# A change to a kernel

A Trainium2 kernel in raw Bass. Each change is traced through the code before it is run; then its result is given, and at the end why.

## The inputs

From the reference program:

~~~python
D_MODEL = 1024
BATCH = 1
SEQ = 512
DEPTH = 2
GRID_W = 64
CTX_LEN = 256
EPS = 1e-6
POOL_WINDOWS = (2, 4, 8, 16)
POOL_GROUPS = len(POOL_WINDOWS)
POOL_GROUP_DIM = D_MODEL // 8
POOL_WIDTH = POOL_GROUPS * POOL_GROUP_DIM
SGU_HEADS = 4
SGU_HEAD_DIM = D_MODEL // 8
SGU_WIDTH = SGU_HEADS * SGU_HEAD_DIM
CHUNK = 128
AB_IN = 2 * POOL_WIDTH + 3 * SGU_WIDTH
AB_MIX = POOL_WIDTH + SGU_WIDTH
FNET_HEADS = 4
FNET_HEAD_DIM = D_MODEL // 8
FNET_WIDTH = FNET_HEADS * FNET_HEAD_DIM
MLA_HEADS = 8
QK_NOPE = 64
QK_ROPE = 32
V_DIM = 64
Q_LORA = D_MODEL // 4
KV_LORA = D_MODEL // 8
MLA_WIDTH = MLA_HEADS * V_DIM
CD_IN = 2 * FNET_WIDTH + Q_LORA + KV_LORA + QK_ROPE + MLA_WIDTH
CD_MIX = FNET_WIDTH + MLA_WIDTH
ROPE_AXIS = QK_ROPE // 2
ROPE_BASE = 10000.0
Q_BLOCK = 128
ALPHA = (2 * DEPTH) ** 0.25
BETA = (8 * DEPTH) ** -0.25
N_EVEN = (DEPTH + 1) // 2
N_ODD = DEPTH // 2
DEPTH_2 = 1
MEM_LEN = 256
NEG_INF = -1e30
CONV_WIDTH = 512
CONV_KERNEL = 31
NSA_HEADS = 8
def setup_inputs(seed=0):
    out = dict(first_inputs(seed))
    for name, value in second_inputs(seed + 1).items():
        if name != "x":
            out[name + "_2"] = value
    return out
def setup_inputs(seed=0):
    import zlib
    import numpy as np
    out = dict(_drawn_inputs(seed))
    spreads = {}
    factors = {'ctx': 8.0,
     'c_ctx': 8.0,
     'ab_b_mod': 8.0,
     'ab_pool_scale': 8.0,
     'ab_sgu_b': 8.0,
     'ab_ln_b': 5.016,
     'cd_b_mod': 8.0,
     'cd_q_norm': 8.0,
     'cd_kv_norm': 8.0,
     'cd_w_q_up': 8.0,
     'cd_w_kv_up': 4.739,
     'cd_ln_b': 4.885,
     'mix_norm_g_2': 6.101,
     'conv_dw_b_2': 3.562,
     'conv_ln_g_2': 6.211,
     'conv_ln_b_2': 7.481,
     'cmp_pos_2': 8.0,
     'cmp_b1_2': 8.0,
     'cmp_b2_2': 8.0,
     'mem_q_norm_g_2': 8.0,
     'mem_kv_norm_g_2': 8.0,
     'peer_norm_g_2': 8.0,
     'peer_w_q_2': 4.14,
     'peer_sub_keys_2': 4.157,
     'peer_u_2': 4.603,
     'peer_v_2': 4.144,
     'final_norm_g_2': 2.823}
    for name, (base, spread) in spreads.items():
        noise = np.random.default_rng([zlib.crc32(name.encode()), seed]).standard_normal(out[name].shape)
        drawn = base * np.exp(spread * noise) if base else spread * noise
        out[name] = __import__('jax').numpy.asarray(drawn.astype(out[name].dtype))
    for name, factor in factors.items():
        out[name] = (out[name] * factor).astype(out[name].dtype)
    return out
~~~

## The kernel

This version passes the check below. Parts that the changes do not touch are left out, as marked.

~~~python
import numpy as np
import concourse.bass as bass
from concourse import mybir
from contextlib import ExitStack
D, L, LC, P = 1024, 512, 256, 128
T = L + LC
KC = D // P
EPS = 1e-6
ALPHA = 4 ** 0.25
NEG = -1e30
SEGS = [(0, L), (L, LC)]
POOL_WINDOWS = (2, 4, 8, 16)
# ... lines 13 to 19 left out
HL = L // 2
# ... lines 21 to 63 left out
class Jobs:
# ... lines 65 to 67 left out
    def take(self, bank):
        self.uses[bank] += 1
        return bank, self.uses[bank]
    def turn(self, n, avoid=()):
        out = []
        for _ in range(n):
            while self.next in avoid:
                self.next = (self.next + 1) % 8
            out.append(self.take(self.next))
# ... lines 77 to 80 left out
def build(nc, a, out):
# ... lines 82 to 88 left out
    with ctx:
# ... lines 90 to 92 left out
        arena = ctx.enter_context(nc.sbuf_tensor("arena", [P, 195 * KB + 64], fp32))
# ... lines 94 to 100 left out
        def area(kb, *shape, dt=None):
            n = int(np.prod(shape))
            v = arena[:, int(kb * KB):int(kb * KB) + n]
            if dt is not None:
                v = v.bitcast(dt)
            if len(shape) == 2:
                v = v.rearrange("p (a b) -> p a b", b=shape[1])
            elif len(shape) == 3:
                v = v.rearrange("p (a b c) -> p a b c", b=shape[1], c=shape[2])
            elif len(shape) == 4:
                v = v.rearrange("p (a b c d) -> p a b c d", b=shape[1], c=shape[2], d=shape[3])
            return v
# ... lines 113 to 124 left out
        X = area(48, KC, T)
        H = area(72, KC, T)
        SQ = H
        A_tok = area(96, 6, 512)
        V_tok = area(108, 6, 512)
        GA = area(120, 4, T)
        GB = area(132, 4, T)
        MIX1 = area(120, 8, T)
        U1 = area(144, 4, T)
# ... lines 134 to 137 left out
        RS1 = area(170, T)
        D1 = area(72, 4, T)
        SUM1 = area(144, T)
        SUM2 = area(96, L)
        MODR_AB = area(144, 2 * D)
        MODR_GATE = area(191, D)
        MODR_CD = area(96, 3 * D)
        KT = area(96, HEADS, T)
        QT = area(120, HEADS, L)
# ... lines 147 to 154 stand in the diff
        MIX2 = area(148, 8, L)
        CQ = area(164, 2, L)
        CKV = area(168, T)
        KR = area(173, T)
        DFTC = area(176, 256)
        WQUP = area(177, 2, 768)
        WKVUP = area(183, D)
        ROPE = area(187, 2, L)
        RTMP = area(191, L)
        NEWTON = ctx.enter_context(nc.sbuf_tensor("newton", [P, 1024], fp32))
        PB = area(80, 2, T)
# ... lines 166 to 172 stand in the diff
        QR = area(104, 4, L)
        KC2 = area(112, 2, 2, L)
        KS = area(120, L)
        KW = area(122, L)
        VSW = area(124, 4, 256)
        CMPW1 = area(128, 2, 16, P)
        UC = area(144, 4, L + TAPS - 1)
        CA = area(153, 4, L)
        CACC = area(161, 4, L)
# ... lines 182 to 205 left out
        MEMT = X[:, :, L:T]
# ... lines 207 to 209 left out
        HM = area(72, 2, KC, HL)
        SQA = area(72, KC, HL)
        RSM2 = area(120, L)
        RSA = area(169, HL)
        MQ = area(96, 2, KC, HL)
        MO = MQ
        MP = area(160, 2, 2, LC)
        MPT = area(164, 2, 2, HL)
        RSM = area(192, LC)
        HA = area(96, KC, HL)
        HB = area(104, KC, HL)
        XB = area(112, KC, HL)
# ... lines 222 to 227 left out
        PQ = area(168, 4, HL)
        S4 = area(172, 4, 256)
        SQB = area(32, 4, HL)
        SUMA = area(168, HL)
        SUMB = area(36, HL)
        VARB = area(37, HL)
        TMPB = area(38, HL)
        RSB = area(39, HL)
# ... lines 236 to 295 left out
        names = """w_used small_loaded inputs_loaded const_ready fold_ready dve_step cond_ready mod_ab_ready mod_cd_ready
            h1_dve h1_act x_scaled sgu_stats sgu_var sgu_sqrt vn_ready ug_ready ab_const_loaded residual
            centered squared rstd_ready scaled norm_ready h_ready fft_const_loaded mla_const_loaded
# ... lines 299 to 303 left out
        S = {n: sem(n) for n in names}
        row_full = [sem(f"row_full{i}") for i in range(len(ROW_KB))]
        def bank(j, n=512, lo=0, p0=0, p1=P):
            return psum[p0:p1, j[0] * 512 + lo:j[0] * 512 + lo + n]
# ... lines 308 to 312 left out
        def full(eng, j):
            eng.wait_ge(bank_full[j[0]], j[1])
        def freed(ins, j):
            ins.then_inc(bank_free[j[0]], 1)
# ... lines 317 to 322 left out
        J = Jobs()
# ... lines 324 to 341 left out
        j_ln_ab = [mean_ab, J.turn(1, means)]
        j_part_ab += J.turn(1, means)
        j_ln_ab[1] += J.turn(1, means)
# ... lines 345 to 354 left out
        j_dft2 = J.turn(4)
        j_fnet = J.turn(4)
# ... lines 357 to 368 left out
        for i in range(N1):
            j_s1[i] = J.take(2 * (i % 2))
            j_pt1[i] = J.take(4)
            if i % 8 == 0:
                j_o1[i // 8] = J.take(6 + (i // 8) % 2)
# ... lines 374 to 404 left out
        for jj in range(4):
            j_o2[jj] = J.take(6 + jj % 2)
            j_cs[jj] = J.take(5)
            j_cpt[jj] = J.take(5)
        j_ln_cv_var = J.take(5)
        for i in range(64):
            j_s2[i] = J.take(i % 2)
            j_pt2[i] = J.take(3 + i % 2)
        j_mk += [J.take(2) for _ in range(4)]
        j_mv = [J.take(2)]
        j_ln_cv = [[J.take(2)], [j_ln_cv_var]]
        j_mv += [J.take(2)]
        J.align()
        j_rms_mq = J.turn(1)
        j_out2 = J.turn(8, [j_rms_mq[0][0]])
        j_mv += J.turn(2)
        j_mq = [[J.take(6 + c % 2) for c in range(8)]]
        j_mq.append([J.take(6 + c % 2) for c in range(4)])
        j_s3 = [[J.take(h % 2) for h in range(4)]]
        j_pt3 = [[J.take(2 + h % 2) for h in range(4)]]
        j_o3 = [[J.take(4 + h % 2) for h in range(4)]]
# ... lines 426 to 436 stand in the diff
        for hp in range(2, HEADS2):
            j_pq.append(J.take(4))
            j_sc.append(J.take(4))
        j_s3.append([J.take(5) for _ in range(4)])
        j_pt3.append([J.take(6) for _ in range(4)])
        j_o3.append([J.take(7) for _ in range(4)])
        j_mo.append([J.take(5 + c % 2) for c in range(8)])
        j_rms_pe.append(J.take(7))
        j_tx.append([J.take(k) for k in (5, 6, 5, 6)])
        j_th.append([J.take(k) for k in (7, 5, 6, 7)])
# ... lines 447 to 452 left out
        def _(sp):
# ... lines 454 to 456 left out
            def load(b, slot):
                sp.dma_start(slots[slot].rearrange("p a k m -> p (a k m)"), a["weights"][b, :, :])\
                  .then_inc(w_full[slot], 16)
# ... lines 460 to 464 left out
            for b in range(N_RING):
# ... lines 466 to 471 left out
                load(b, BLOCK_SLOT[b])
# ... lines 473 to 485 left out
        def _(pe):
# ... lines 487 to 555 left out
            for half in range(2):
                w = weights("ab_in", half)
                for t in range(6):
# ... lines 559 to 562 left out
                    for k in range(KC):
                        if (half, t) == (0, 0):
                            pe.wait_ge(S["h1_dve"], k + 1)
                        ins = mm(bank(j), H[:, k, t * P:(t + 1) * P], w[:, :, k, :], start=(k == 0), stop=(k == KC - 1))
                    done(ins, j)
                release_block(j)
            for b in range(3):
                w = weights("ab_in", 2 + b)
                for c in range(4):
                    for s, (lo, n) in enumerate(SEGS):
                        feat(j_ab_feat[8 * b + 2 * c + s], w[:, c, :, :], H, lo, n)
# ... lines 574 to 609 left out
            chunk_sum(j_ln_ab[0][0], SUM1[:, 0:L], L, 15)
            chunk_sum(j_ln_ab[0][1], SUM1[:, L:T], LC, 16)
# ... lines 612 to 615 left out
            norm_total(j_ln_ab[1][0], j_part_ab[0], L)
            norm_parts(j_part_ab[1], SQ, L, LC, KC, S["squared"], KC)
            norm_total(j_ln_ab[1][1], j_part_ab[1], LC)
            w = weights("cd_in", 0)
            for c in range(2):
                feat(j_cq[c], w[:, c, :, :], H, 0, L, ready=0 if c == 0 else None)
            for s, (lo, n) in enumerate(SEGS):
                if s == 1:
                    pe.wait_ge(S["h_ready"], 16)
                feat(j_ckv[s], w[:, 2, :, :], H, lo, n)
                feat(j_kr[s], w[:, 3, :, :], H, lo, n, m=32)
            release_block(j_kr[1])
            for b, jobs in ((1, j_fin), (2, j_fg), (3, j_dg)):
                w = weights("cd_in", b)
                for c in range(4):
                    feat(jobs[c], w[:, c, :, :], H, 0, L)
# ... lines 632 to 640 left out
            for s, (lo, n) in enumerate(SEGS):
                claim(pe, j_lora[1 + s])
                done(mm(bank(j_lora[1 + s], n), ones[:, :], LSQ[:, lo:lo + n], start=True, stop=True), j_lora[1 + s])
            pe.wait_ge(S["fft_const_loaded"], 48)
            read_out(pe, j_fin)
            for t in range(4):
                for hp in range(2):
                    j = j_dft1[2 * t + hp]
                    claim(pe, j)
                    for q in range(2):
                        ins = mm(bank(j, 256, 256 * q), F_IN[:, 2 * hp + q, t * P:(t + 1) * P], DFTC[:, :],
                                 start=True, stop=True)
                    done(ins, j)
            read_out(pe, j_dft1)
            for h in range(4):
# ... lines 656 to 669 stand in the diff
            claim(pe, j_krr[0])
            done(mm(bank(j_krr[0], L, p1=32), RROT[0:32, 0:32], KR[0:32, 0:L], start=True, stop=True), j_krr[0])
            pe.wait_ge(S["lora_ready"], 4)
            def rotary_partner(h):
                read_out(pe, [j_qup[h]])
                claim(pe, j_qrr[h])
                done(mm(bank(j_qrr[h], p0=64, p1=96), RROT[64:96, 0:32], QT[64:96, h, :], start=True, stop=True), j_qrr[h])
            for h in range(8):
                claim(pe, j_qup[h])
# ... lines 679 to 693 left out
            def scores1(i):
# ... lines 695 to 701 left out
                done(mm(bank(j, 256, 512), QT[0:QK, h, qt * P:(qt + 1) * P], KT[0:QK, h, 512:T], start=True, stop=True), j)
# ... lines 703 to 737 left out
            read_out(pe, j_fnet + j_o1)
# ... lines 739 to 769 left out
            for b, jobs in ((0, j_ca), (1, j_cb), (2, j_q2), (3, j_k2)):
                w = weights("in2", b)
                for c in range(4):
                    feat(jobs[c], w[:, c, :, :], H, 0, L, ready=16 if (b, c) == (0, 0) else None)
                release_block(jobs[3])
            w = weights("in2", 4)
            for t in range(4):
                if t == 2:
                    read_out(pe, j_q2 + j_k2)
                    for c in range(4):
                        claim(pe, j_qr2[c])
                        done(mm(bank(j_qr2[c]), RMAT[:, :], QN[:, c, :], start=True, stop=True), j_qr2[c])
                    for c, src in enumerate((KS, KW)):
                        claim(pe, j_kr2[c])
                        done(mm(bank(j_kr2[c]), RMAT[:, :], src[:, :], start=True, stop=True), j_kr2[c])
# ... lines 785 to 791 stand in the diff
                j = j_hid[kv]
                claim(pe, j)
                for lp in range(16):
                    src = KC2[:, kv, :, 2 * lp:2 * lp + 16 * (N_CMP - 1) + 1:16]
                    ins = mm(bank(j, 2 * N_CMP), CMPW1[:, kv, lp, :], src, start=(lp == 0), stop=(lp == 15))
                done(ins, j)
            read_out(pe, j_hid)
            claim(pe, j_kct[0])
            for g in range(2):
                ins = mm(bank(j_kct[0], N_CMP, p0=64 * g, p1=64 * g + 64), CMPW2[:, 0, :], HD[:, 0, N_CMP * g:N_CMP * (g + 1)],
# ... lines 802 to 933 left out
            def memory_queries(s, c):
                w = weights("mem_q", c // 4)
                j = j_mq[s][c]
                claim(pe, j)
                for k in range(KC):
                    if c == 0:
                        pe.wait_ge(S["h_ready"], 24 + 8 * s + k + 1)
                    ins = mm(bank(j, HL), w[:, c % 4, k, :], HM[:, s, k, :], start=(k == 0), stop=(k == KC - 1))
                done(ins, j)
                if s == 1 and c % 4 == 3:
                    release_block(j)
            def scores3(s, h):
                j = j_s3[s][h]
                claim(pe, j)
                read_out(pe, j_mq[s][2 * h:2 * h + 2])
# ... lines 949 to 953 left out
            def transpose3(s, h):
# ... lines 955 to 957 left out
                for kt in range(2):
                    for qt in range(2):
                        ins = nc.tensor.transpose(bank(j, P, kt * HL + qt * P), MP[:, h % 2, qt, kt * P:(kt + 1) * P], ident[:, :])
                done(ins, j)
            def values3(s, h):
# ... lines 963 to 965 left out
                for c in range(2):
                    for kt in range(2):
                        ins = mm(bank(j, HL, HL * c), MV[:, kt, h * 256 + c * P:h * 256 + (c + 1) * P], MPT[:, h % 2, kt, :],
                                 start=(kt == 0), stop=(kt == 1))
                done(ins, j)
            for c in range(5):
                memory_queries(0, c)
            scores3(0, 0)
            memory_queries(0, 5)
            scores3(0, 1)
            memory_queries(0, 6)
            transpose3(0, 0)
            memory_queries(0, 7)
            transpose3(0, 1)
            values3(0, 0)
            memory_queries(1, 0)
            scores3(0, 2)
            memory_queries(1, 1)
# ... lines 984 to 986 left out
            memory_queries(1, 2)
            transpose3(0, 3)
            values3(0, 2)
            memory_queries(1, 3)
            values3(0, 3)
            def mem_o_step(s, first, last):
                for n in range(first, last):
# ... lines 994 to 996 left out
                    if k == 0:
                        claim(pe, j)
                    if c == 0 and k % 2 == 0:
                        read_out(pe, [j_o3[s][k // 2]])
                    ins = mm(bank(j, HL), w[:, c % 4, k, :], MO[:, s, k, :], start=(k == 0), stop=(k == KC - 1))
                    if k == KC - 1:
                        done(ins, j)
                        if s == 1 and c % 4 == 3:
                            pe.wait_ge(bank_full[j[0]], j[1])
# ... lines 1006 to 1011 stand in the diff
                    ins = nc.tensor.transpose(bank(job, P, m * P), src[:, m0 + m, t * P:(t + 1) * P], ident[:, :])
                done(ins, job)
            def query_steps(hp, first, last):
                s, m = hp // 8, hp // 2
                pe.wait_ge(S["pq_full"], 16 * (m + 1))
                j = j_pq[hp]
                for n in range(first, last):
                    p, k = divmod(n, KC)
                    if n == 0:
# ... lines 1021 to 1023 left out
                    ins = mm(bank(j, HL, HL * p), PQW[:, 2 * (hp % 2) + p, k, :], (HA, HB)[s][:, k, :], start=(k == 0), stop=(k == KC - 1))
# ... lines 1025 to 1059 left out
            def second_half(b):
# ... lines 1061 to 1070 left out
                if b == e + 4:
                    chunk_sum(j_rms_pe[1], SUMB[:, :], HL, 48)
# ... lines 1073 to 1097 left out
                done(ins, j)
            first_queries(0, 0)
            first_queries(0, 1)
            first_queries(1, 0)
            pe.wait_ge(S["subk_loaded"], 16)
            first_scores(0)
            first_queries(1, 1)
            token_major(j_tx[0][0], X, 0, 0)
            first_scores(1)
            for m in range(1, 4):
# ... lines 1108 to 1114 stand in the diff
            for n in range(ITEMS):
                for q, b in enumerate(ITEM_BATCHES[n]):
                    weighted_rows(b)
                    if n % 2 == 0 and n // 2 + 2 < HEADS2:
                        query_steps(n // 2 + 2, 2 * q, 2 * q + 2)
                    if n % 2 == 1 and q == 2 and n // 2 + 2 < HEADS2:
                        key_scores(n // 2 + 2)
                    second_half(b)
        @block.scalar
        def _(act):
            fn = nc.scalar.activation
            def copy_out(j, dst, n=512, func=ACT.Copy, p0=0, p1=P, free=True, lo=0):
                full(act, j)
                ins = fn(dst, bank(j, n, lo, p0, p1), func)
                if free:
                    freed(ins, j)
# ... lines 1131 to 1142 left out
            for k in range(KC):
                fn(H[:, k, L:T], X[:, k, L:T], ACT.Identity, bias=mod_ab[:, k, 1:2], scale=mod_ab[:, 8 + k, 1:2])\
# ... lines 1145 to 1178 left out
            full(act, j_ln_ab[1][0])
            part_out(j_part_ab[1], LC)
            root(j_ln_ab[1][0], RS1[:, 0:L], L)
            act.wait_ge(S["mod_cd_ready"], 1)
            def modulated(s, lo, n):
                for k in range(KC):
                    act.wait_ge(S["scaled"], KC * s + k + 1)
                    fn(H[:, k, lo:lo + n], X[:, k, lo:lo + n], ACT.Identity, bias=fold_b[:, k, s:s + 1],
                       scale=fold_g[:, k, s:s + 1]).then_inc(S["h_ready"], 1)
            modulated(0, 0, L)
            root(j_ln_ab[1][1], RS1[:, L:T], LC)
# ... lines 1190 to 1198 left out
            fn(LSQ[:, :], CKV[:, :], ACT.Square).then_inc(S["lora_sq"], 1)
# ... lines 1200 to 1204 left out
            part_out(j_part_mem[0], LC)
            for jobs, dst in ((j_fg, FG), (j_dg, DG)):
                for c in range(4):
                    copy_out(jobs[c], dst[:, c, :], func=ACT.Silu)
            root(j_rms_mem[0], RSM[:, :], LC)
            root(j_lora[0], RSQ[:, :], L)
            root(j_lora[1], RSKV[:, 0:L], L)
            root(j_lora[2], RSKV[:, L:T], LC)
            for n in range(8):
# ... lines 1214 to 1220 stand in the diff
            for hp in range(4):
                for s, (lo, n) in enumerate(SEGS):
                    copy_out(j_kup[2 * hp + s], KT[0:64, 2 * hp, lo:lo + n], n, p1=64, free=False)
                    copy_out(j_kup[2 * hp + s], KT[0:64, 2 * hp + 1, lo:lo + n], n, p0=64, p1=P)
            for t in range(6):
                copy_out(j_vup[t], VT[:, t, :])
            def soft_exp(i, buf, n, scale, j):
                act.wait_ge(S["p_max"], i + 1)
                ins = fn(buf, bank(j, n), ACT.Exp, bias=nmx[:, i % 8:i % 8 + 1], scale=scale,
                         accum_out=rsum[:, i % 8:i % 8 + 1])
                freed(ins, j)
# ... lines 1232 to 1238 left out
            for i in range(N1 + 1):
                if i < N1:
                    after(i, j_pt1)
                    soft_exp(i, PB[:, i % 2, :], T, QK ** -0.5, j_s1[i])
                if i >= 1:
                    pt_out(0, i - 1, j_pt1[i - 1], PTB[(i - 1) % 4][:, :], T, ring=4)
# ... lines 1245 to 1277 left out
            for kv in range(2):
                read_out(act, [j_pos[kv]])
                full(act, j_hid[kv])
                freed(fn(HD[:, kv, 0:2 * N_CMP], bank(j_hid[kv], 2 * N_CMP), ACT.Gelu_apprx_tanh,
# ... lines 1282 to 1284 left out
            freed(fn(KCT[:, 0:N_CMP], bank(j_kct[0], N_CMP), ACT.Identity, bias=vc("cmp_b2")), j_kct[0])
# ... lines 1286 to 1341 left out
            def memory_queries_out(s, c):
                copy_out(j_mq[s][c], MQ[:, s, c, :], HL)
            def exp3(s, h):
# ... lines 1345 to 1350 left out
                freed(ins, j)
            def transposed3(s, h):
                copy_out(j_pt3[s][h], MPT[:, h % 2, :, :].rearrange("p a b -> p (a b)"))
            def values_out(s, h):
                j = j_o3[s][h]
                full(act, j)
                freed(fn(MO[:, s, 2 * h:2 * h + 2, :], bank(j).rearrange("p (a b) -> p a b", a=2), ACT.Copy), j)
            for c in range(5):
                memory_queries_out(0, c)
            exp3(0, 0)
            memory_queries_out(0, 5)
            exp3(0, 1)
            memory_queries_out(0, 6)
            transposed3(0, 0)
            memory_queries_out(0, 7)
            transposed3(0, 1)
            values_out(0, 0)
            memory_queries_out(1, 0)
            exp3(0, 2)
            memory_queries_out(1, 1)
            exp3(0, 3)
            transposed3(0, 2)
            values_out(0, 1)
            memory_queries_out(1, 2)
            transposed3(0, 3)
            values_out(0, 2)
            memory_queries_out(1, 3)
            values_out(0, 3)
            for k in range(KC):
# ... lines 1380 to 1385 stand in the diff
                if hp >= 2:
                    act.wait_ge(S["select_step"], (2 * (hp - 2) + 1) * SELECT_STEPS + 1)
                copy_out(j_sc[hp], S4[:, 2 * (hp % 2):2 * (hp % 2) + 2, :].rearrange("p a b -> p (a b)"))
            def topk_exp(n):
                act.wait_ge(S["topk_max"], n + 1)
                fn(gexp[:, :], best[:, :], ACT.Exp, bias=nbest[:, :], accum_out=gsum[:, :]).then_inc(S["topk_exp"], 1)
            def activate(b):
                rows_ = BATCHES[b]
                act.wait_ge(S["u_dotted"], rows_[-1] + 1)
                x = DOTS[:, rows_[0]:rows_[-1] + 1]
# ... lines 1396 to 1434 left out
            def first_query_out(t):
                full(act, j_pq0[t])
                freed(fn(PQ[:, 0:2, t * P:(t + 1) * P], bank(j_pq0[t], 2 * P).rearrange("p (a b) -> p a b", a=2), ACT.Copy), j_pq0[t])
            first_query_out(0)
            copy_out(j_sc0[0], S4[:, 0, :], 256)
            first_query_out(1)
            copy_out(j_tx[0][0], HTT[0][:, 0:512])
            copy_out(j_sc0[1], S4[:, 1, :], 256)
            for m in range(1, 4):
                copy_out(j_tx[0][m], HTT[m // 2][:, 512 * (m % 2):512 * (m % 2) + 512])
# ... lines 1445 to 1451 stand in the diff
            query_out(1)
            scores_out(1)
            for n in range(ITEMS):
                for q, b in enumerate(ITEM_BATCHES[n]):
                    if (n, q) == (20, 0):
                        for t in range(2):
                            square(t)
                        roots(0, 2)
                    activate(b)
# ... lines 1461 to 1487 left out
        def _(dve):
# ... lines 1489 to 1505 left out
            def modulation_sums(job, bias, dst, first, n):
# ... lines 1507 to 1509 left out
                freed(ins, job)
# ... lines 1511 to 1516 left out
            link(v.reduce_sum(sel[:, :], ident[:, :].rearrange("p (q s) -> p s q", s=32)[:, 0:2, :], axis=AX))
# ... lines 1518 to 1521 left out
            for k in range(KC):
                v.tensor_scalar(H[:, k, 0:L], X[:, k, 0:L], mod_ab[:, 8 + k, 0:1], mod_ab[:, k, 0:1], ALU.mult, ALU.add)\
# ... lines 1524 to 1541 left out
            for c in range(4):
                for s, (lo, n) in enumerate(SEGS):
                    j = j_ab_feat[8 + 2 * c + s]
                    full(dve, j)
                    freed(v.tensor_copy(U1[:, c, lo:lo + n], bank(j, n)), j)
            for i in range(8):
# ... lines 1548 to 1551 left out
                freed(v.tensor_copy(D1[:, g, lo:lo + n], bank(j, n)), j)
            read_out(dve, j_ab_feat[0:8])
            for i in range(8):
# ... lines 1555 to 1558 left out
                freed(v.scalar_tensor_tensor(out=GA[:, g, lo:lo + n], in0=bank(j, n), scalar=vc("pool_scale", g),
# ... lines 1560 to 1567 left out
            for i in range(8):
# ... lines 1569 to 1573 left out
                freed(v.tensor_tensor(GB[:, h, lo:lo + n], bank(j, n), GB[:, h, lo:lo + n], ALU.mult), j)
# ... lines 1575 to 1588 left out
            for c in range(8):
                for s, (lo, n) in enumerate(SEGS):
                    j = j_ab_out[2 * c + s]
                    full(dve, j)
                    freed(v.scalar_tensor_tensor(out=X[:, c, lo:lo + n], in0=bank(j, n), scalar=mod_ab[:, 16 + c, s:s + 1],
# ... lines 1594 to 1597 left out
            def center(j, buf, lo, n, kc, size):
# ... lines 1599 to 1605 left out
                freed(v.tensor_copy(spare_col[:, :], bank(j, 1)), j)
            def variance(j, size, n):
                full(dve, j)
                freed(v.tensor_scalar(NEWTON[:, 0:n], bank(j, n), 1.0 / size, EPS, ALU.mult, ALU.add), j)
# ... lines 1610 to 1629 left out
            for s, (lo, n) in enumerate(SEGS):
                center(j_ln_ab[0][s], X, lo, n, KC, D)
            variance(j_ln_ab[1][0], D, L)
# ... lines 1633 to 1645 left out
            variance(j_ln_ab[1][1], D, LC)
            inverse(RS1[:, L:T], LC)
            scale(RS1[:, L:T], X, L, LC, KC)
# ... lines 1649 to 1657 left out
            invert(j_lora[1], RSKV[:, 0:L], P)
            invert(j_lora[2], RSKV[:, L:T], P, LC)
            for c in range(2):
                v.scalar_tensor_tensor(out=CQ[:, c, :], in0=CQ[:, c, :], scalar=vc("q_norm", c), in1=RSQ[:, :],
                                       op0=ALU.mult, op1=ALU.mult).then_inc(S["lora_ready"], 1)
            for lo, n in SEGS:
                v.scalar_tensor_tensor(out=CKV[:, lo:lo + n], in0=CKV[:, lo:lo + n], scalar=vc("kv_norm"),
                                       in1=RSKV[:, lo:lo + n], op0=ALU.mult, op1=ALU.mult).then_inc(S["lora_ready"], 1)
            read_out(dve, j_fg + j_dg)
# ... lines 1667 to 1673 stand in the diff
            link(v.tensor_tensor(RTMP[0:32, :], bank(j, p1=32), ROPE[0:32, 1, :], ALU.mult))
            link(v.tensor_tensor(KR[0:32, 0:L], KR[0:32, 0:L], ROPE[0:32, 0, :], ALU.mult))
            freed(v.tensor_tensor(KR[0:32, 0:L], KR[0:32, 0:L], RTMP[0:32, :], ALU.add), j)
            read_out(dve, [j])
            for h in range(8):
                j = j_qrr[h]
                full(dve, j)
                link(v.tensor_tensor(RTMP[64:96, :], bank(j, p0=64, p1=96), ROPE[64:96, 1, :], ALU.mult))
                link(v.tensor_tensor(QT[64:96, h, :], QT[64:96, h, :], ROPE[64:96, 0, :], ALU.mult))
                freed(v.tensor_tensor(QT[64:96, h, :], QT[64:96, h, :], RTMP[64:96, :], ALU.add), j)
                read_out(dve, [j])
            def row_max(i, j, n, scale):
                c = i % 8
                full(dve, j)
                link(v.reduce_max(mx[:, c:c + 1], bank(j, n), axis=AX))
# ... lines 1689 to 1698 left out
            row_max(0, j_s1[0], T, QK ** -0.5)
            row_max(1, j_s1[1], T, QK ** -0.5)
            for i in range(N1):
                normalise(i, j_s1[i], PB[:, i % 2, :])
                if i + 2 < N1:
                    row_max(i + 2, j_s1[i + 2], T, QK ** -0.5)
                if i % 8 == 3 and i > 3:
                    j = j_o1[i // 8 - 1]
                    full(dve, j)
                    freed(v.tensor_tensor(DG[:, i // 8 - 1, :], bank(j), DG[:, i // 8 - 1, :], ALU.mult), j)
            j = j_o1[3]
            full(dve, j)
            freed(v.tensor_tensor(DG[:, 3, :], bank(j), DG[:, 3, :], ALU.mult), j)
# ... lines 1712 to 1731 left out
            for c in range(8):
                j = j_cd_out[c]
                full(dve, j)
                freed(v.scalar_tensor_tensor(out=X[:, c, 0:L], in0=bank(j), scalar=mod_cd[:, 16 + c, 0:1],
# ... lines 1736 to 1748 left out
            rms_apply(RS2[:, :], "mix_g", X, H, L)
            for kv in range(2):
                j = j_pos[kv]
                full(dve, j)
                freed(v.tensor_tensor(cmp_bias[:, kv:kv + 1], bank(j, 1), vc("cmp_b1", kv), ALU.add), j)
# ... lines 1754 to 1777 left out
            for n_, j in enumerate(j_qr2 + j_kr2):
# ... lines 1779 to 1784 left out
                freed(v.tensor_tensor(dst, dst, tmp, ALU.add), j)
                read_out(dve, [j])
            def cmp_shift(jj):
# ... lines 1788 to 1794 left out
                freed(v.tensor_tensor(pc[:, 4:8, :], s3[:, 4:8, :], CMASK[:, :, 0:N_CMP], ALU.add), j)
                read_out(dve, [j])
                link(v.reduce_max(cmx[:, :], pc, axis=AX))
                v.tensor_tensor(pc, pc, cmx[:, :].rearrange("p (t o) -> p t o", o=1).to_broadcast([P, 8, N_CMP]),
                                ALU.subtract).then_inc(S["cmp_shifted"], 1)
            def cmp_normalise(jj):
                dve.wait_ge(S["cmp_exp"], jj + 1)
                link(v.reduce_sum(csum[:, :], PC[:, :, 0:N_CMP], axis=AX))
# ... lines 1803 to 1813 left out
            def masked_max(p):
                for i in (2 * p, 2 * p + 1):
                    c, n, j = i % 8, (ITEMS2[i][1] + 1) * P, j_s2[i]
                    full(dve, j)
                    freed(v.tensor_tensor_reduce(out=SM[:, i % 4, 0:n], in0=bank(j, n), in1=MASK[:, L - n:L], scale=1.0,
# ... lines 1819 to 1839 left out
            for p in range(32):
# ... lines 1841 to 1849 left out
                if p % 8 == 1 and p > 1:
                    j = j_o2[p // 8 - 1]
                    full(dve, j)
                    freed(v.tensor_copy(OATT[:, p // 8 - 1, :], bank(j)), j)
# ... lines 1854 to 1864 left out
            freed(v.tensor_copy(OATT[:, 3, :], bank(j)), j)
            for c in range(8):
                j = j_out2[c]
                full(dve, j)
                freed(v.tensor_tensor(X[:, c, 0:L], bank(j), X[:, c, 0:L], ALU.add), j)
# ... lines 1870 to 1872 left out
            for s in range(2):
                for k in range(KC):
                    v.scalar_tensor_tensor(out=HM[:, s, k, :], in0=X[:, k, HL * s:HL * s + HL], scalar=vc("memq_g", k),
                                           in1=RSM2[:, HL * s:HL * s + HL], op0=ALU.mult, op1=ALU.mult).then_inc(S["h_ready"], 1)
            counts["h"] += 2 * KC
            def row_max3(s, h):
# ... lines 1879 to 1881 left out
                link(v.reduce_max(mx[:, c:c + 2], bank(j).rearrange("p (a b) -> p a b", a=2), axis=AX))
# ... lines 1883 to 1893 left out
            for c in range(8):
                j = j_mo[0][c]
                full(dve, j)
                freed(v.tensor_tensor(X[:, c, 0:HL], bank(j, HL), X[:, c, 0:HL], ALU.add), j)
                dve.wait_ge(S["squared"], 44 + c + 1)
                add_chunk(SUMA[:, :], SQA[:, c, :], c == 0)
            invert(j_rms_pe[0], RSA[:, :], D, HL)
            rms_apply(RSA[:, :], "peer_g", X, HA, HL)
            def second_half(b):
# ... lines 1903 to 1907 left out
                for c in range(8):
                    j = j_mo[1][c]
                    if b == MEM_O_END[c] + 2:
# ... lines 1911 to 1913 left out
                        freed(v.tensor_tensor(XB[:, c, :], bank(j, HL), XB[:, c, :], ALU.add), j)
# ... lines 1915 to 1919 left out
                if b == e + 6:
                    full(dve, j)
                    freed(v.tensor_scalar(VARB[:, :], bank(j, HL), 1.0 / D, EPS, ALU.mult, ALU.add), j)
# ... lines 1923 to 1963 left out
            def experts(n):
                for p, pf in enumerate((paf, pbf)):
                    chained(v.tensor_tensor(EQ[:, :, :], along_j(pf[:, :]), along_k(vc("iota16", 0, 16)), ALU.is_equal), n)
                    chained(v.tensor_tensor(EQ[:, :, :], EQ[:, :, :], along_k(tidf[:, p * 16:(p + 1) * 16]), ALU.mult), n)
                    chained(v.reduce_sum(exf[:, p * 16:(p + 1) * 16], EQ[:, :, :], axis=AX), n)
# ... lines 1969 to 1992 left out
            def add_y(t):
                for q in range(2):
                    full(dve, j_y[t][q])
                freed(v.tensor_tensor(HTT[t][:, 0:512], HTT[t][:, 0:512], bank(j_y[t][0]), ALU.add), j_y[t][0])
                freed(v.tensor_tensor(HTT[t][:, 512:D], HTT[t][:, 512:D], bank(j_y[t][1]), ALU.add), j_y[t][1])
# ... lines 1998 to 2047 left out
        def _(pool):
            g = nc.gpsimd
            def load(dst, name, ready):
                pool.dma_start(dst, a[name]).then_inc(S[ready], 16)
            def flat2(x):
                return x.rearrange("p a b -> p (a b)")
            def flat3(x):
                return x.rearrange("p a b c -> p (a b c)")
            pool.wait_ge(S["h1_dve"], KC)
            load(flat3(POOLM[:, :, :, :]), "pool_band", "ab_const_loaded")
            load(flat2(POOLW[:, :, :]), "pool_w", "ab_const_loaded")
            load(flat2(SGUW[:, :, :]), "sgu_w", "ab_const_loaded")
            load(flat2(SGUB[:, :, :]), "sgu_b", "ab_const_loaded")
            load(flat2(WQUP[:, :, :]), "w_q_up", "mla_const_loaded")
            load(WKVUP[:, :], "w_kv_up", "mla_const_loaded")
            load(flat2(ROPE[:, :, :]), "rope", "mla_const_loaded")
            load(RROT[:, :], "rope_swap", "mla_const_loaded")
            load(DFTC[:, :], "dft_c", "fft_const_loaded")
            for c in range(4):
                read_out(pool, j_ab_feat[8 + 2 * c:10 + 2 * c] + j_ab_feat[16 + 2 * c:18 + 2 * c])
                g.tensor_tensor(GB[:, c, :], U1[:, c, :], GB[:, c, :], ALU.mult).then_inc(S["ug_ready"], 1)
                pool.wait_ge(S["ug_ready"], c + 1)
                pool.wait_ge(S["ab_const_loaded"], 64)
                g.tensor_tensor(U1[:, c, :].rearrange("p (t i) -> p t i", i=P), GB[:, c, :].rearrange("p (t i) -> p t i", i=P),
                                SGUB[:, c, :].rearrange("p (o i) -> p o i", o=1).to_broadcast([P, 6, P]), ALU.mult)\
                    .then_inc(S["ug_biased"], 1)
# ... lines 2074 to 2080 stand in the diff
            full(pool, j_dft2[3])
            for h in range(8):
                g.tensor_copy(KT[64:96, h, :], KR[0:32, :]).then_inc(S["k_rope_ready"], 1)
            full(pool, j_o1[3])
            load(POSI[:, :], "positions", "pos_loaded")
            for dst, name in ((flat3(CMPW1[:, :, :, :]), "cmp_w1"), (flat2(CMASK[:, :, :]), "cmp_mask"),
                              (RMAT[:, :], "nsa_swap"), (flat2(CMPW2[:, :, :]), "cmp_w2"), (flat2(CPOS[:, :, :]), "cmp_pos")):
                load(dst, name, "nsa_const_loaded")
            full(pool, j_cd_out[7])
            g.memset(KCT[:, :], 0.0)
# ... lines 2091 to 2095 left out
            load(MASK[:, :], "mask", "mask_loaded")
            full(pool, j_mq[0][3])
            load(flat2(SUBK[:, :, :]), "sub_keys", "subk_loaded")
            read_out(pool, j_out2)
            for c in range(KC):
                g.tensor_copy(XB[:, c, :], X[:, c, HL:L]).then_inc(S["xb_ready"], 1)
            pool.wait_ge(S["xb_ready"], KC)
            read_out(pool, j_tx[0])
            for i in range(N_ROWS):
# ... lines 2105 to 2122 left out
                g.indirect_dma_start(out=ROW[ROW_PLACE[i]][:, :], out_offset=None, in_=a["peer_uv"],
                                     in_offset=bass.IndirectOffsetOnAxis(ap=IDX[:, n, e:e + 1], axis=0))\
                 .then_inc(row_full[ROW_PLACE[i]], 16)
def chunks(w):
    n = w.shape[1] // 512
    return w.reshape(KC, P, n, 4, P).transpose(2, 1, 3, 0, 4).reshape(n, P, 4 * KC * P)
def columns(v):
    return v.reshape(-1, P).T
def pad(w, n):
    return np.concatenate([w, np.zeros((w.shape[0], n - w.shape[1]), w.dtype)], axis=1)
def constants():
    f = np.float32
    t = np.arange(L)
    band = np.zeros((P, 4, 5, P), f)
    for g, w in enumerate(POOL_WINDOWS):
        lo, hi = np.clip(t - w // 2, 0, L), np.clip(t + w - w // 2, 0, L)
        m = ((t[None, :] >= lo[:, None]) & (t[None, :] < hi[:, None])) / (hi - lo)[:, None] - np.eye(L)
        for i, (o, s) in enumerate(((0, 0), (1, 1), (3, 3), (1, 0), (0, 1))):
            band[:, g, i, :] = m[o * P:(o + 1) * P, s * P:(s + 1) * P].T
# ... lines 2142 to 2148 stand in the diff
    for base in (0, 64):
        for i in range(32):
            angle = ((t // 64) if i < 16 else (t % 64)).astype(f) * inv[i % 8]
            rope[base + i, 0], rope[base + i, 1] = np.cos(angle), np.sin(angle)
            first = i % 16 < 8
            swap[base + (i + 8 if first else i - 8), i] = -1.0 if first else 1.0
    nsa_swap = np.zeros((P, P), f)
    inv_freq = np.zeros((P, 1), f)
    for g in range(2):
# ... lines 2158 to 2161 left out
    q = np.arange(P)
    mask = np.concatenate([np.zeros((P, L - P)), np.where(q[None, :] <= q[:, None], 0.0, NEG)], axis=1)
    ends = np.arange(32) * 16 + 31
    cmp_mask = np.where(ends[None, None, :] <= (q[:, None] + P * np.arange(4)[None, :])[:, :, None], 0.0, NEG)
    return {"pool_band": band.reshape(P, -1), "dft_c": dft_c.astype(f), "dft_l": dft_l.reshape(P, -1).astype(f),
            "rope": rope.reshape(P, -1), "rope_swap": swap, "nsa_swap": nsa_swap, "inv_freq": inv_freq,
            "mask": mask.astype(f), "cmp_mask": cmp_mask.reshape(P, -1).astype(f),
            "cmp_valid": (q >= 31).astype(f)[:, None], "iota16": np.tile(np.arange(16, dtype=f), (P, 1)),
            "ident": np.eye(P, dtype=f)}
def kernel(**inputs):
    import concourse.bacc as bacc
    from concourse.bass_utils import run_bass_kernel_spmd
    i = {k: np.asarray(x) for k, x in inputs.items()}
    c = constants()
    heads = [4 * g + j for j in range(4) for g in range(2)]
    ab = i["ab_w_in"][0]
    cd = i["cd_w_in"][0]
    w2 = i["w_in_2"][0]
# ... lines 2180 to 2185 stand in the diff
        i["ab_w_mod"][0][:, 2 * D:3 * D],
        i["cd_w_mod"][0][:, 0:2 * D],
        i["ab_w_out"][0],
        i["cd_w_mod"][0][:, 2 * D:3 * D],
# ... lines 2190 to 2201 stand in the diff
        return w.reshape(n, P, -1).transpose(1, 0, 2).reshape(P, -1)
    vecs = {
        "cond": np.stack([i["c"][0].reshape(KC, P), i["c_ctx"].reshape(KC, P)], axis=2).transpose(1, 0, 2).reshape(P, 16),
        "ab_b_mod": columns(i["ab_b_mod"][0]), "cd_b_mod": columns(i["cd_b_mod"][0]),
        "pool_scale": columns(i["ab_pool_scale"][0]), "ab_ln_g": columns(i["ab_ln_g"][0]), "ab_ln_b": columns(i["ab_ln_b"][0]),
        "cd_ln_g": columns(i["cd_ln_g"][0]), "cd_ln_b": columns(i["cd_ln_b"][0]), "q_norm": columns(i["cd_q_norm"][0]),
        "kv_norm": columns(i["cd_kv_norm"][0]), "mix_g": columns(i["mix_norm_g_2"][0]),
        "memq_g": columns(i["mem_q_norm_g_2"][0]), "memkv_g": columns(i["mem_kv_norm_g_2"][0]),
        "peer_g": columns(i["peer_norm_g_2"][0]),
        "conv_w": i["conv_dw_w_2"][0].reshape(TAPS, 4, P).transpose(2, 1, 0).reshape(P, 4 * TAPS),
        "conv_b": columns(i["conv_dw_b_2"][0]), "conv_ln_g": columns(i["conv_ln_g_2"][0]),
        "conv_ln_b": columns(i["conv_ln_b_2"][0]), "cmp_b1": i["cmp_b1_2"][0].T,
        "cmp_b2": np.concatenate([i["cmp_b2_2"][0, 0], i["cmp_b2_2"][0, 0]])[:, None],
        "inv_freq": c.pop("inv_freq"), "cmp_valid": c.pop("cmp_valid"), "iota16": c.pop("iota16"),
    }
    arrays = {
        "weights": np.concatenate([chunks(m) for m in mats], axis=0),
        "vec": np.concatenate([vecs[n] for n, _ in VEC_SIZES], axis=1),
        "rows": i["cmp_b2_2"][0, 1][None, :],
        "sgu_b": np.broadcast_to(i["ab_sgu_b"][0].reshape(1, -1), (P, 4 * P)),
        "xin": tok.reshape(T, KC, P).transpose(2, 1, 0).reshape(P, KC * T),
        "mem": i["mem_2"][0].reshape(LC, KC, P).transpose(2, 1, 0).reshape(P, KC * LC),
        "pool_w": i["ab_pool_w"][0].transpose(1, 0, 2).reshape(P, -1),
# ... lines 2225 to 2231 stand in the diff
        "positions": np.broadcast_to(i["positions_2"][0:1], (P, L)),
        "sub_keys": i["peer_sub_keys_2"][0].reshape(16, P, P).transpose(2, 0, 1).reshape(P, -1),
        "final_g": np.broadcast_to(i["final_norm_g_2"][None, :], (P, D)),
        "peer_uv": np.concatenate([i["peer_u_2"][0], i["peer_v_2"][0]], axis=1),
        **c,
    }
    nc = bacc.Bacc("TRN2", target_bir_lowering=False, num_devices=1)
    feeds, aps = {}, {}
    for name, x in arrays.items():
        x = np.ascontiguousarray(x)
        feeds[f"in_{name}"] = x
        aps[name] = nc.dram_tensor(f"in_{name}", x.shape, mybir.dt.from_np(x.dtype), kind="ExternalInput").ap()
# ... lines 2244 to 2246 left out
    return got.reshape(1, L, D)
~~~

## The check

Each version is built for the chip and then run in the instruction-level simulator with its race detector on. The run must end, and the outputs must be finite and agree with the reference within bounds. A version can fail by a data race, a semaphore race, a deadlock, NaN or inf, wrong values, a read of memory that it has not written, or a refusal by the build. The simulator fills memory that was never written with NaN and refuses most reads of bytes that still belong to an earlier tile.

## Change 1, to the kernel above

~~~diff
--- before.py
+++ after.py
@@ -147,8 +147,8 @@
         VT = area(136, 6, 512)
         F_IN = area(96, 4, L)
         FAB = area(104, 4, 4, 256)
-        DFTL = area(120, 2, 4, L)
-        FNETW = area(136, 4, 512)
+        DFTL = area(120, 2, 4, HL + 1)
+        FNETW = area(128.25, 2, 4, 512)
         SPEC = area(72, 4, L)
         FG = area(148, 4, L)
         DG = area(156, 4, L)
@@ -166,7 +166,7 @@
         PTB = [area(kb, T) for kb in (86, 89, 92, 164)]
         RSQ = area(92, L)
         RSKV = area(80, T)
-        LSQ = area(144, T)
+        LSQ = area(145, T)
         CQSQ = [area(171, L), area(193, L)]
         RROT = area(195, 32)
         QN = area(96, 4, L)
@@ -426,11 +426,12 @@
         J.align()
         j_rms_pe = J.turn(1)
         j_mo = [J.turn(8, [j_rms_pe[0][0]])]
+        j_mq[1] += [J.take(5)]
         j_pq0 = [J.take(4), J.take(6)]
         j_sc0 = [J.take(1), J.take(2)]
         j_tx = [[J.take(k) for k in (0, 3, 5, 7)]]
         j_th = [[J.take(k) for k in (4, 6, 0, 3)]]
-        j_mq[1] += [J.take(k) for k in (5, 7, 5, 7)]
+        j_mq[1] += [J.take(k) for k in (7, 5, 7)]
         j_pq = [None, J.take(4)]
         j_sc = [None, J.take(2)]
         j_y = [[J.take(2 * (t % 2)), J.take(2 * (t % 2) + 1)] for t in range(4)]
@@ -656,14 +657,17 @@
                 claim(pe, j_dft2[h])
                 for t in range(4):
                     for q in range(2):
-                        ins = mm(bank(j_dft2[h]), FAB[:, t, h, q * P:(q + 1) * P], DFTL[:, q, t, :],
+                        ins = mm(bank(j_dft2[h], HL + 1), FAB[:, t, h, q * P:(q + 1) * P], DFTL[:, q, t, :],
                                  start=(t == 0 and q == 0), stop=(t == 3 and q == 1))
                 done(ins, j_dft2[h])
             read_out(pe, j_dft2)
             for m in range(4):
                 claim(pe, j_fnet[m])
                 for k in range(4):
-                    ins = mm(bank(j_fnet[m]), FNETW[:, k, m * P:(m + 1) * P], SPEC[:, k, :], start=(k == 0), stop=(k == 3))
+                    mm(bank(j_fnet[m], HL + 1), FNETW[:, 0, k, m * P:(m + 1) * P], SPEC[:, k, 0:HL + 1], start=(k == 0), stop=(k == 3))
+                for k in range(4):
+                    ins = mm(bank(j_fnet[m], HL - 1, HL + 1), FNETW[:, 1, k, m * P:(m + 1) * P], SPEC[:, k, 1:HL],
+                             start=(k == 0), stop=(k == 3))
                 done(ins, j_fnet[m])
             read_out(pe, j_kr)
             pe.wait_ge(S["mla_const_loaded"], 48)
@@ -785,7 +789,7 @@
                 j = j_v2[t]
                 claim(pe, j)
                 for k in range(KC):
-                    ins = mm(bank(j, 384), H[:, k, t * P:(t + 1) * P], w[:, 0:3, k, :], start=(k == 0), stop=(k == KC - 1))
+                    ins = mm(bank(j, 280), H[:, k, t * P:(t + 1) * P], w[:, :, k, 0:70], start=(k == 0), stop=(k == KC - 1))
                 done(ins, j)
             release_block(j)
             for kv in range(2):
@@ -1006,6 +1010,7 @@
                             pe.sem_inc(S["mem_o_used"], 1)
             mem_o_step(0, 0, 8 * KC)
             chunk_sum(j_rms_pe[0], SUMA[:, :], HL, 40)
+            memory_queries(1, 4)
             def token_major(job, src, m0, t):
                 claim(pe, job)
                 for m in range(4):
@@ -1108,7 +1113,7 @@
                 token_major(j_tx[0][m], X, 4 * (m % 2), m // 2)
             for m in range(4):
                 token_major(j_th[0][m], HA, 4 * (m % 2), m // 2)
-            for c in range(4, 8):
+            for c in range(5, 8):
                 memory_queries(1, c)
             query_steps(1, 0, 2 * KC)
             key_scores(1)
@@ -1214,7 +1219,7 @@
                 t, hp = divmod(n, 2)
                 copy_out(j_dft1[n], FAB[:, t, 2 * hp:2 * hp + 2, :].rearrange("p a b -> p (a b)"))
             for h in range(4):
-                copy_out(j_dft2[h], SPEC[:, h, :])
+                copy_out(j_dft2[h], SPEC[:, h, 0:HL + 1], HL + 1)
             full(act, j_fnet[3])
             for h in range(8):
                 copy_out(j_qup[h], QT[0:QK, h, :], p1=QK)
@@ -1380,6 +1385,7 @@
                 read_out(act, [j_mo[0][k]])
                 fn(SQA[:, k, :], X[:, k, 0:HL], ACT.Square).then_inc(S["squared"], 1)
             root(j_rms_pe[0], RSA[:, :], HL)
+            memory_queries_out(1, 4)
             def query_out(hp):
                 copy_out(j_pq[hp], PQ[:, 2 * (hp % 2):2 * (hp % 2) + 2, :].rearrange("p a b -> p (a b)"))
             def scores_out(hp):
@@ -1445,7 +1451,7 @@
             for m in range(4):
                 copy_out(j_th[0][m], HNT[m // 2][:, 512 * (m % 2):512 * (m % 2) + 512])
             topk_exp(0)
-            for c in range(4, 7):
+            for c in range(5, 7):
                 memory_queries_out(1, c)
             topk_exp(1)
             memory_queries_out(1, 7)
@@ -1667,7 +1673,8 @@
             for m in range(4):
                 j = j_fnet[m]
                 full(dve, j)
-                freed(v.tensor_tensor(FG[:, m, :], bank(j), FG[:, m, :], ALU.mult), j)
+                v.tensor_tensor(FG[:, m, 0:HL + 1], bank(j, HL + 1), FG[:, m, 0:HL + 1], ALU.mult)
+                freed(v.tensor_tensor(FG[:, m, HL + 1:L], bank(j, HL - 1, HL + 1)[:, ::-1], FG[:, m, HL + 1:L], ALU.mult), j)
             dve.wait_ge(S["mla_const_loaded"], 48)
             j = j_krr[0]
             full(dve, j)
@@ -2074,7 +2081,9 @@
             full(pool, j_ab_out[14])
             full(pool, j_ab_out[15])
             load(flat3(DFTL[:, :, :, :]), "dft_l", "fft_const_loaded")
-            load(flat2(FNETW[:, :, :]), "fnet_w", "fft_const_loaded")
+            for s in range(2):
+                full(pool, j_ln_ab[0][s])
+            load(flat3(FNETW[:, :, :, :]), "fnet_w", "fft_const_loaded")
             pool.wait_ge(S["h_ready"], 16)
             pool.dma_start(MEMT, a["mem"].rearrange("p (k m) -> p k m", k=KC)).then_inc(S["mem_loaded"], 16)
             read_out(pool, j_krr + j_kr)
@@ -2142,7 +2151,7 @@
     ac = 2 * np.pi * (np.outer(np.arange(P), np.arange(P)) % P) / P
     al = 2 * np.pi * (np.outer(t, t) % L) / L
     dft_c = np.concatenate([np.cos(ac), -np.sin(ac)], axis=1) / np.sqrt(L * P)
-    dft_l = np.stack([np.cos(al), np.sin(al)]).reshape(2, 4, P, L).transpose(2, 0, 1, 3)
+    dft_l = np.stack([np.cos(al), np.sin(al)])[:, :, 0:HL + 1].reshape(2, 4, P, HL + 1).transpose(2, 0, 1, 3)
     inv = (np.float32(10000.0) ** (-np.arange(0, 16, 2, dtype=f) / 16)).astype(f)
     rope = np.zeros((P, 2, L), f)
     swap = np.zeros((P, 32), f)
@@ -2180,6 +2189,7 @@
     out2 = i["w_out_2"][0]
     q2 = np.concatenate([w2[:, 1024 + 64 * h:1088 + 64 * h] for h in heads], axis=1)
     kv2 = [w2[:, 1536 + P * n:1664 + P * n] for n in range(6)]
+    v2 = np.concatenate([kv2[3], kv2[5], w2[:, 2304:2328]], axis=1)
     mats = [
         i["ab_w_mod"][0][:, 0:2 * D],
         np.concatenate([ab[:, 0:512], ab[:, 1536:2048], ab[:, 512:1024], ab[:, 1024:1536], ab[:, 2048:2560]], axis=1),
@@ -2190,12 +2200,13 @@
         np.concatenate([pad(cd[:, 1024:1440], 512), cd[:, 0:512], cd[:, 512:1024], cd[:, 1440:1952]], axis=1),
         i["cd_w_out"][0], i["w_mem_k_2"][0][:, 0:512],
         np.concatenate([w2[:, 0:1024], q2, kv2[0], kv2[1], kv2[2], kv2[4],
-                        pad(np.concatenate([kv2[3], kv2[5], w2[:, 2304:2328]], axis=1), 512)], axis=1),
+                        *[pad(v2[:, 70 * n:70 * n + 70], P) for n in range(4)]], axis=1),
         i["w_mem_k_2"][0][:, 512:D], i["w_mem_v_2"][0][:, 0:512],
         np.concatenate([out2[0:512]] + [out2[512 + 64 * h:576 + 64 * h] for h in heads], axis=0),
         i["w_mem_v_2"][0][:, 512:D], i["w_mem_q_2"][0], i["w_mem_o_2"][0], i["peer_w_q_2"][0],
     ]
     kvup = i["cd_w_kv_up"][0].reshape(P, HEADS, 2, 64)
+    fnet, mirrored = i["cd_fnet_w"][0], (P - np.arange(P)) % P
     x, cx = i["x"][0], i["ctx"][0]
     tok = np.concatenate([x, cx], axis=0)
     def rows_of(w, n):
@@ -2225,7 +2236,7 @@
         "sgu_w": i["ab_sgu_w"][0].transpose(2, 0, 1).reshape(P, -1),
         "w_q_up": rows_of(i["cd_w_q_up"][0], 2),
         "w_kv_up": kvup.transpose(0, 2, 1, 3).reshape(P, D),
-        "fnet_w": rows_of(i["cd_fnet_w"][0], 4),
+        "fnet_w": np.concatenate([rows_of(w, 4) for w in (fnet, fnet.reshape(4, P, -1)[:, mirrored].reshape(fnet.shape))], axis=1),
         "cmp_w1": i["cmp_w1_2"][0].reshape(2, 16, P, P).transpose(2, 0, 1, 3).reshape(P, -1),
         "cmp_w2": i["cmp_w2_2"][0].transpose(1, 0, 2).reshape(P, -1),
         "cmp_pos": i["cmp_pos_2"][0].reshape(2, 16, P).transpose(2, 0, 1).reshape(P, -1),
~~~

### Trace

1. Hunks in order.
 - Buffers: DFTL becomes `area(120, 2, 4, HL + 1)`; FNETW becomes `area(128.25, 2, 4, 512)`; LSQ goes from 144 to 145.
 - Jobs: `j_mq[1]` takes bank 5 right after `j_mo`; the remaining three take 7, 5, 7.
 - PE: dft2 writes 257 columns; fnet becomes two groups per bank, 257 and 255 columns; j_v2 is 280 columns from `w[:, :, k, 0:70]`; `memory_queries(1, 4)` is issued earlier.
 - ACT: SPEC copy of 257 columns; `memory_queries_out(1, 4)` moves earlier.
 - DVE: the FG product becomes two instructions, the second reading PSUM reversed.
 - Pool: two waits on `j_ln_ab[0]` before the fnet_w load.
 - Host: dft_l truncated; v2 split into 70-column pieces; fnet_w doubled with mirrored rows.

2. Byte ranges, taking KB as 256 floats. DFTL holds 2*4*257 = 2056 floats, 8224 bytes, so 120 to 128.03 KiB. FNETW starts at float 32832 and holds 4096 floats: 128.25 to 144.25. DFTL and FNETW do not meet. Formerly the pair covered 120 to 144, so the only added bytes are 144 to 144.25. The arena total does not grow.

3. Who else owns 144 to 144.25? Of the printed buffers: U1, MODR_AB, SUM1 (144 to 147), VT (136 to 148), and later UC. SUM1 is the recent one: PE reads it in `chunk_sum(j_ln_ab[0][0], SUM1[:, 0:L], L, 15)` and the second call. Could the DMA overwrite SUM1 before that read? Pool now runs `full(pool, j_ln_ab[0][s])` for both s, and each is the completion of the matmul that read SUM1. PE got there after DVE's sums were written. MIX1 (120 to 144) is covered by the retained waits on j_ab_out[14] and [15]. U1's readers come before ab_out. Closed by the two waits.

4. The end of FNETW's life: QT (120 to 136) and VT are written by ACT. QT's copy follows `full(act, j_fnet[3])`, whose increment sits on the last matmul of the second group. The Trainium skill's TensorE page says matmuls start and complete in program order, so all earlier FNETW and DFTL reads are over. VT's copies come later on ACT. Closed.

5. LSQ at 145 to 148 stops short of FG at 148 and clears FNETW. ACT writes LSQ after its waits on j_ln_ab[1][0], a PE job after the SUM1 reads. VT covers LSQ as before; ACT writes VT from j_vup, which PE finishes after the j_lora matmuls that read LSQ. The four area lines 134 to 137 are left out; U1 holds 144 to 156 in that phase, and no printed buffer takes 147 to 148 live.

6. Do the new Pool waits make a cycle? PE computes j_ln_ab[0] without needing fft_const_loaded; its wait for 48 comes far later. Three loads, 3*16 = 48, still hold. Both waits are on growing counters that PE alone raises. No cycle.

7. Mathematics. SPEC[k, l] is the real part of a two-dimensional transform of real data, so Y[512-l, (128-k)%128] = Y[l, k]. Output column l = 511 needs l' = 1 with rows k mirrored. Host: `fnet.reshape(4, P, -1)[:, mirrored]` swaps rows within each head; mirroring is its own inverse. The concatenation gives [s, k, m] order, matching `FNETW[:, 1, k, ...]`. dft_l reshapes to (2,4,128,257), transposed to partition first: 2056 per row, equal to DFTL.

8. Indices. Second group: `SPEC[:, k, 1:HL]` is l' = 1..255, into bank columns 257..511, column 257+i holding l' = 1+i. DVE reads reversed: FG column 257 gets i = 254, l' = 255, and 512-257 = 255. A middle one: FG column 384 is j = 127, i = 127, l' = 128. Last: FG column 511 gets i = 0, l' = 1. All agree. SPEC columns 0..256 are written by the copy before `read_out(pe, j_fnet...)` is relevant; the reader's range 0:257 is exactly the written one, if PE's waits at claim and between stages hold.

9. That last condition needs a line: the printed wait before the fnet loop is `read_out(pe, j_dft2)`, and each j_dft2 is freed by the ACT copy into SPEC. So step 8's mention of j_fnet was the wrong list; this one closes it.

10. PSUM groups. The second `start` in a bank clears written-bits over the whole bank, not data; the first group has stopped by then, so its 257 columns stay. The PSUM page says so. No column is left unwritten: 257 + 255 = 512, one bank. Odd widths occur elsewhere (N_CMP columns, one column).

11. DVE pair. The first product has no increment; the second frees the bank. Might PE refill or read FG before the first completes? VectorE's queue is FIFO and, per the skill page, the next op does not start until the pipe empties, so the second's completion follows the first. Their FG columns, 0:257 and 257:512, are disjoint. The reversed read is one PSUM input with step -1, a step the skill lists as legal for VectorE. How the slicing syntax treats `::-1` is not printed.

12. Memory queries. Bank 5 take order: j_mo, mq4, tx[2], mq6. PE order: mem_o_step, chunk_sum, `memory_queries(1, 4)`, token_major tx[2], then c = 5, 6, 7. They match. Bank 7: tx[3], mq5, mq7 in both. Jobs total 4+1+3 = 8.

13. Could it stall? PE's claim of bank 5 needs the earlier user freed; the mo users are freed by DVE's X additions, which wait on ACT's SQA squares, issued before ACT reaches `memory_queries_out(1, 4)`. ACT empties mq4 before first_query_out(0), and PE issues it before first_queries. No cycle.

14. Data there: HM[:, 1] is 80 to 88 KiB; SQA overwrites only 72 to 80. MQ[:, 1, 4] is 108 to 109; HA ends at 104. Block 1 of mem_q was already in use for s = 0 and is released only at c = 7. Closed.

15. j_v2: 128+128+24 = 280 = 4*70. `chunks` places piece n in quarter n, so column 70n+m is v2's column; the rhs [128,4,70] gives 280 outputs in the old order. Columns 280 to 383 were padding. The readers are left out; the meaningful data ends at 280.

16. Weighing. No fault was found. The riskiest new access is the FNETW load over SUM1's first 256 bytes, closed by `full(pool, j_ln_ab[0][s])`; the residual doubt is the reversed PSUM slice and the hidden j_v2 readers. The forecast is a pass.

Verdict before the run: it passes the check (chance of passing: 85 in 100).

### Result

The version passed the check. It also gave the right result on a Trainium2 chip.

## Why change 1 passed

A near version failed with a data race:

~~~text
RaceCondition: Single-core race (core 0)
WRITE(arena) without proper synchronization with prior op READ(arena) which is PE instruction #609, but this WRITE is only synchronized with PE instructions through #608. The current op is SDMA packets on SWDGE queue 0 (qPoolDynamic) engines 0,1,2,3,4,5,6,7,8,9,10,11,12,13,14,15 (#10 on engine 0).
Prior Instruction I-948 :  PE Matmult wait:S[chunks_summed]>=15 out=[dt.float32@psum_set:[[4096, 128], [1, 512]]] in=[dt.float32@arena_set+36864:[[49984, 128], [1, 512]], dt.float32@ones_set:[[128, 128], [1, 128]]] start_tensor_calc=True stop_tensor_calc=True tile_size=(128, 128) tile_position=(0, 0)  update:S[bank_full0]++1
[cut]
~~~

From that version to this one:

~~~diff
--- before.py
+++ after.py
@@ -2082,4 +2082,6 @@
             full(pool, j_ab_out[15])
             load(flat3(DFTL[:, :, :, :]), "dft_l", "fft_const_loaded")
+            for s in range(2):
+                full(pool, j_ln_ab[0][s])
             load(flat3(FNETW[:, :, :, :]), "fnet_w", "fft_const_loaded")
             pool.wait_ge(S["h_ready"], 16)
~~~

The easiest break is the enlarged FNETW. `FNETW = area(128.25, 2, 4, 512)` starts at float 32832 and holds 4096, so it ends at 36928. `SUM1 = area(144, T)` starts at float 36864, so the load covers its first 64 floats (256 bytes) per partition. PE reads them in `chunk_sum(j_ln_ab[0][0], SUM1[:, 0:L], L, 15)`.

The lines that keep it right are `for s in range(2):` with `full(pool, j_ln_ab[0][s])`, placed before the `fnet_w` load. The near version differs only by lacking them. Its message names that pair: a Pool-queue DMA write to the arena, synchronized with PE through #608, against PE #609, which reads 512 columns at offset 36864, waits for `chunks_summed` at 15 and raises `bank_full0`. The Pool wait for `j_ab_out[15]` orders the load only after earlier PE work.

The rule comes from the message and the code: a DMA that overwrites bytes must be ordered after their last reader. By address only the wait with s = 0 is needed, because `SUM1[:, L:T]` starts at float 37376; a version with that wait alone was not run. The run passed in the simulator and on the chip.

The trace in hindsight. Step 3 decided it: it found the SUM1 overlap and the two Pool waits.

Step 5 is false in "U1 holds 144 to 156 in that phase". When LSQ is written, U1 is dead, as step 3 itself says, and FG and DG own 148 to 164.

Step 11 overstates "the next op does not start until the pipe empties". The VectorE page adds that an op that is not held starts earlier, and that the drain is not a visibility fence. The strict FIFO queue and disjoint FG columns remain.

Step 8's wrong wait list was corrected in step 9.

Steps 5 and 15 rest partly on left-out lines. The result settles the doubts over the reversed PSUM slice and the hidden `j_v2` readers.

To carry over. When a DMA-loaded buffer grows or moves within a hand-placed arena, compute its new end in bytes and check that the issuing queue waits for the last reader of every buffer it now reaches, even by 256 bytes per partition.
